# A change to a kernel

A Trainium2 kernel in Tile. Each change is traced through the code before it is run; then its result is given, and at the end why.

## The inputs

From the reference program:

~~~python
D_MODEL = 1024
BATCH = 1
SEQ = 1024
DEPTH = 2
ROPE_THETA = 10000.0
QBLOCK = 128
NORM_EPS = 1e-6
NEG_INF = -1e30
MLA_HEADS = 8
MLA_Q_LORA = 384
MLA_KV_LORA = 256
MLA_NOPE = 64
MLA_ROPE = 32
MLA_V = 64
SWA_HEADS = 8
SWA_KV_HEADS = 2
SWA_HD = 64
SWA_WINDOW = 128
DIFF_HEADS = 4
DIFF_HD = 64
FOX_HEADS = 8
FOX_HD = 64
FORGET_BIAS_MEAN = 3.0
EVEN_WIDTH = MLA_HEADS * MLA_V + SWA_HEADS * SWA_HD
ODD_WIDTH = DIFF_HEADS * 2 * DIFF_HD + FOX_HEADS * FOX_HD
EVEN_SPLITS = [MLA_Q_LORA, MLA_KV_LORA, MLA_ROPE, SWA_HEADS * SWA_HD,
               SWA_KV_HEADS * SWA_HD, SWA_KV_HEADS * SWA_HD, EVEN_WIDTH]
ODD_SPLITS = [DIFF_HEADS * 2 * DIFF_HD, DIFF_HEADS * 2 * DIFF_HD, DIFF_HEADS * 2 * DIFF_HD,
              FOX_HEADS * FOX_HD, FOX_HEADS * FOX_HD, FOX_HEADS * FOX_HD, FOX_HEADS, ODD_WIDTH]
EVEN_IN = sum(EVEN_SPLITS)
ODD_IN = sum(ODD_SPLITS)
kernel_name = 'hybrid_mla_swa_diff_fox_block'
_drawn_inputs = setup_inputs
def setup_inputs(seed: int = 0) -> dict:
    key = jax.random.key(seed)
    ks = jax.random.split(key, 20)
    n_even = (DEPTH + 1) // 2
    n_odd = DEPTH // 2
    def nrm(k, shape, std):
        return std * jax.random.normal(k, shape, jnp.float32)
    return {
        'x': nrm(ks[0], (BATCH, SEQ, D_MODEL), 1.0),
        'c': nrm(ks[1], (BATCH, D_MODEL), 1.0),
        'w_ada': nrm(ks[2], (DEPTH, D_MODEL, 3 * D_MODEL), 0.5 * D_MODEL ** -0.5),
        'b_ada': nrm(ks[3], (DEPTH, 3 * D_MODEL), 0.01),
        'g_pre': 1.0 + nrm(ks[4], (DEPTH, D_MODEL), 0.02),
        'g_post': 1.0 + nrm(ks[5], (DEPTH, D_MODEL), 0.02),
        'ev_w_in': nrm(ks[6], (n_even, D_MODEL, EVEN_IN), D_MODEL ** -0.5),
        'ev_q_norm': 1.0 + nrm(ks[7], (n_even, MLA_Q_LORA), 0.02),
        'ev_kv_norm': 1.0 + nrm(ks[8], (n_even, MLA_KV_LORA), 0.02),
        'ev_w_uq': nrm(ks[9], (n_even, MLA_Q_LORA, MLA_HEADS * (MLA_NOPE + MLA_ROPE)), MLA_Q_LORA ** -0.5),
        'ev_w_ukv': nrm(ks[10], (n_even, MLA_KV_LORA, MLA_HEADS * (MLA_NOPE + MLA_V)), MLA_KV_LORA ** -0.5),
        'ev_sinks': nrm(ks[11], (n_even, SWA_HEADS), 0.5),
        'ev_w_out': nrm(ks[12], (n_even, EVEN_WIDTH, D_MODEL), EVEN_WIDTH ** -0.5),
        'od_w_in': nrm(ks[13], (n_odd, D_MODEL, ODD_IN), D_MODEL ** -0.5),
        'od_forget_bias': FORGET_BIAS_MEAN + nrm(ks[14], (n_odd, FOX_HEADS), 0.5),
        'od_lambda': nrm(ks[15], (n_odd, 4, DIFF_HD), 0.1),
        'od_subln': 1.0 + nrm(ks[16], (n_odd, 2 * DIFF_HD), 0.02),
        'od_w_out': nrm(ks[17], (n_odd, ODD_WIDTH, D_MODEL), ODD_WIDTH ** -0.5),
    }
def setup_inputs(seed=0):
    import zlib
    import numpy as np
    out = dict(_drawn_inputs(seed))
    spreads = {}
    factors = {'b_ada': 3.006,
     'g_pre': 5.278,
     'g_post': 6.526,
     'ev_q_norm': 8.0,
     'ev_kv_norm': 8.0,
     'ev_sinks': 8.0,
     'od_subln': 8.0}
    for name, (base, spread) in spreads.items():
        noise = np.random.default_rng([zlib.crc32(name.encode()), seed]).standard_normal(out[name].shape)
        drawn = base * np.exp(spread * noise) if base else spread * noise
        out[name] = __import__('jax').numpy.asarray(drawn.astype(out[name].dtype))
    for name, factor in factors.items():
        out[name] = (out[name] * factor).astype(out[name].dtype)
    return out
~~~

## The kernel

This version passes the check below. Parts that the changes do not touch are left out, as marked.

~~~python
import math
from contextlib import ExitStack
import numpy as np
import concourse.bass as bass
import concourse.tile as tile
from concourse import mybir
from concourse._compat import with_exitstack
F32 = mybir.dt.float32
F32R = mybir.dt.float32r
I32 = mybir.dt.int32
BF16 = mybir.dt.bfloat16
AF = mybir.ActivationFunctionType
ALU = mybir.AluOpType
PSUM = bass.MemoryType.PSUM
DRAM = bass.MemoryType.DRAM
NEG = -1.0e30
BIG = 3.0e38
EPS = 1e-6
C = 512
LAM_INIT = 0.8 - 0.6 * math.exp(-0.3 * 1)
# ... lines 21 to 27 stand in the diff
        self.sb = ctx.enter_context(tc.tile_pool(name="sb", bufs=1))
        self.ps = ctx.enter_context(tc.tile_pool(name="ps", bufs=1, space=PSUM))
        self.dr = ctx.enter_context(tc.tile_pool(name="dr", bufs=1, space=DRAM))
        self.sb2 = None
        self.BUFS = dict(self.BUFS)
        self.n = 0
        d = lambda name, shape: self.dr.tile(shape, F32, name=name, tag=name)
        self.x1d = d("x1d", [2, 128, 8, C])
        self.ogd = d("ogd", [2, 8, 2, 128, C])
# ... lines 37 to 44 left out
    EARLY = ("h", "wr", "wh", "wl", "t", "x8", "sm", "qk", "g")
    PE = mybir.EngineType.PE
    def t(self, tag, shape, dt=F32, bufs=None, pool=None):
        self.n += 1
        pool = pool or (self.sb if tag in self.EARLY else self.sb2)
        return pool.tile(shape, dt, name=f"{tag}_{self.n}", tag=tag, bufs=bufs or self.BUFS[tag])
    def tmp(self):
        return self.t("t", [128, C])
    def hl(self, tag):
# ... lines 54 to 60 stand in the diff
    def small(self, n=1):
        return self.t("sm", [128, 4])[:, :n]
    def split(self, hi, lo, src, lo_eng=None):
# ... lines 64 to 99 stand in the diff
                    p = self.bank(dense)[:m, :cols]
                    for kc in range(nk):
                        self.kstep(p, w, k0 + kc, src[ch][kc], kc == 0, kc == nk - 1)
                        yield 0.65 * cols / C
                        if kc == 1 and late:
                            late.pop(0)()
                    f = use(ch, p)
                    if f:
                        late.append(f)
            if mark and mark(n):
                yield ("mark", mark(n))
        for f in late:
            f()
    def squares(self, tiles):
        nc = self.nc
        for i, t in enumerate(tiles):
# ... lines 116 to 119 left out
            else:
                nc.vector.tensor_tensor(out=acc, in0=acc, in1=s, op=ALU.add)
        return acc
    def rstd(self, s, n):
        nc = self.nc
        nb = s.shape[-1] // 128
        p = self.psum("pt")
        for b in range(nb):
            nc.tensor.matmul(p[:, b:b + 1], s[:, b * 128:b * 128 + 128], self.ones, start=True, stop=True)
        v, w, y = (self.small(nb) for _ in range(3))
        nc.vector.tensor_scalar(v, p[:, :nb], 1.0 / n, EPS, op0=ALU.mult, op1=ALU.add)
        nc.vector.tensor_scalar(y.bitcast(I32), v.bitcast(I32), -0.5, 1597463007.0, op0=ALU.mult, op1=ALU.add)
        for _ in range(3):
            nc.vector.scalar_tensor_tensor(out=w, in0=v, scalar=-0.5, in1=y, op0=ALU.mult, op1=ALU.mult)
            nc.vector.tensor_tensor(out=w, in0=w, in1=y, op=ALU.mult)
            nc.vector.scalar_tensor_tensor(out=y, in0=w, scalar=1.5, in1=y, op0=ALU.add, op1=ALU.mult)
        r = self.psum("pt")[:, :nb * 128]
# ... lines 137 to 140 left out
    def setup(self):
        nc, I = self.nc, self.I
        self.vecs = self.const("vecs", [128, I["vecs"].shape[1]])
        nc.sync.dma_start(self.vecs, I["vecs"])
# ... lines 145 to 150 left out
        nc.scalar.activation(th, self.v_c, AF.Tanh, scale=0.5)
        nc.vector.tensor_scalar(th, th, 0.5, 0.5, op0=ALU.mult, op1=ALU.add)
# ... lines 153 to 156 left out
        nc.sync.dma_start(self.ident, I["ident"])
    def setup2(self):
        nc, I = self.nc, self.I
        tri = self.tmp()
        nc.sync.dma_start(tri[:, :256], I["masks"])
        self.mask = self.const("mask", [128, 1024], BF16)
        nc.vector.memset(self.mask[:, :896], 0.0)
        nc.vector.tensor_copy(self.mask[:, 896:], tri[:, 128:256])
# ... lines 165 to 171 left out
        nc.sync.dma_start(lp[:, :256], I["lam"])
        l2 = self.t("sm8", [128, 8], bufs=1, pool=self.sb)
        for i in range(2):
# ... lines 175 to 177 left out
            nc.vector.tensor_reduce(out=l2[:, i:i + 1], in_=pr, axis=mybir.AxisListType.X, op=ALU.add)
        nc.scalar.activation(l2[:, 0:2], l2[:, 0:2], AF.Exp)
        self.nlam = self.const("nlam", [128, 1])
        nc.vector.scalar_tensor_tensor(out=self.nlam, in0=l2[:, 1:2], scalar=-LAM_INIT, in1=l2[:, 0:1],
                                       op0=ALU.add, op1=ALU.subtract)
# ... lines 183 to 186 left out
        nc.sync.dma_start(self.rc, I["rc"])
        nc.sync.dma_start(self.rs, I["rs"])
    def ada(self, l, w, tiles, a, raw, quick=False, direct=8):
        nc = self.nc
        n = 128 * len(tiles)
        a = a[:, :n]
        rest = []
        for kc in range(8):
            r = raw()[:, :n]
            nc.sync.dma_start(r, w(kc))
            if kc >= direct:
                rest.append(r)
            elif kc and (quick or quick is None and kc % 2):
                nc.vector.scalar_tensor_tensor(out=a, in0=r, scalar=self.sc[:, kc:kc + 1], in1=a,
                                               op0=ALU.mult, op1=ALU.add)
            else:
                nc.scalar.activation(r if kc else a, r, AF.Copy, scale=self.sc[:, kc:kc + 1])
                if kc:
                    nc.gpsimd.tensor_tensor(out=a, in0=a, in1=r, op=ALU.add)
            yield 1.0
        with self.tc.high_priority(offset=60 if quick else 0):
            self.mod_tiles(l, tiles, a, rest, direct)
    def mod_tiles(self, l, tiles, a, rest, direct):
        nc = self.nc
        p = self.psum("pt")
        for j in range(len(tiles)):
            parts = [(r, self.sc[:, direct + i:direct + i + 1]) for i, r in enumerate(rest)] + [(a, self.ones)]
            for i, (r, f) in enumerate(parts):
                nc.tensor.matmul(p[:, j:j + 1], r[:, j * 128:j * 128 + 128], f, start=(i == 0), stop=(i == len(parts) - 1))
        runs = []
        for j, t in enumerate(tiles):
            if runs and t == runs[-1][1] + runs[-1][2] and t % 8:
                runs[-1][2] += 1
            else:
                runs.append([j, t, 1])
        for j, t, n in runs:
            m = self.mod[l][:, t:t + n]
            nc.vector.tensor_tensor(out=m, in0=p[:, j:j + n], in1=self.v_bada[:, l * 24 + t:l * 24 + t + n], op=ALU.add)
            if t // 8 == 1:
                nc.vector.scalar_tensor_tensor(out=m, in0=m, scalar=1.0, in1=self.v_gpre[:, l * 8 + t - 8:l * 8 + t - 8 + n],
                                               op0=ALU.add, op1=ALU.mult)
            elif t // 8 == 2:
# ... lines 229 to 239 stand in the diff
        nc.vector.scalar_tensor_tensor(out=x, in0=x, scalar=a, in1=r, op0=ALU.mult, op1=ALU.mult)
        hi, lo = self.hl("h")
        if kc % 2:
            nc.scalar.activation(x, x, AF.Identity, bias=b)
            self.split(hi, lo, x, nc.gpsimd)
        else:
            nc.scalar.activation(hi, x, AF.Identity, bias=b)
            nc.vector.scalar_tensor_tensor(out=lo, in0=x, scalar=b, in1=hi.bitcast(F32),
                                           op0=ALU.add, op1=ALU.subtract)
        return hi, lo
    def rope(self, p, ch):
        nc = self.nc
        cs = slice(ch * C, ch * C + C)
# ... lines 253 to 259 left out
        nc.vector.tensor_tensor(out=z, in0=z, in1=s, op=ALU.add)
        return z
    def gate(self, p, dst):
        nc = self.nc
        th = self.tmp()
        nc.scalar.activation(th, p, AF.Tanh, scale=0.5)
        nc.vector.scalar_tensor_tensor(out=dst, in0=th, scalar=1.0, in1=p, op0=ALU.add, op1=ALU.mult)
# ... lines 267 to 273 stand in the diff
        return z
    def turn_tokens(self, z):
        nc = self.nc
        pt = self.psum("pt")
        for i in range(4):
            nc.tensor.transpose(pt[:, i * 128:i * 128 + 128], z[:, i * 128:i * 128 + 128], self.ident)
        return pt
    def v_split(self, src, ch, V, heads, eng):
        nc = self.nc
        src = src.rearrange("p (b h d) -> p b h d", b=4, h=heads)
        hi = V[:, ch * 4:ch * 4 + 4, :, 0, :]
        lo = V[:, ch * 4:ch * 4 + 4, :, 1, :]
        for h in range(heads):
            self.split(hi[:, :, h], lo[:, :, h], src[:, :, h], eng)
    @staticmethod
    def rows(hh):
        return slice(64 * hh, 64 * hh + 64), slice(64 - 64 * hh, 128 - 64 * hh)
    def stack_q(self, src):
        nc = self.nc
        out = []
        for hh in range(2):
            r, s = self.rows(hh)
            Q = self.t("qk", [128, C], F32R)
            nc.scalar.activation(Q[r], src[r], AF.Copy)
            nc.vector.tensor_tensor(out=Q[s], in0=src[r], in1=Q[r].bitcast(F32), op=ALU.subtract)
            out.append((Q, Q[r]))
        return out
    def stack_k(self, src):
        nc = self.nc
        out = []
        L = self.t("qk", [128, C], F32R)
        for hh in range(2):
            r, s = self.rows(hh)
            K = self.t("qk", [128, C], F32R)
            nc.scalar.activation(K[r], src[r], AF.Copy)
            nc.sync.dma_start(K[s].bitcast(F32), K[r].bitcast(F32))
            nc.vector.tensor_tensor(out=L[r], in0=src[r], in1=K[r].bitcast(F32), op=ALU.subtract)
            out.append((K, L[r]))
        return out
    def scores(self, qs, ks, i, keys, S, causal=False):
# ... lines 314 to 318 left out
        while k0 < k1:
            e = min(k1, (k0 // 4 + 1) * 4)
            w = (e - k0) * 128
            s = slice((k0 % 4) * 128, (k0 % 4) * 128 + w)
            dst = S[:, o:o + w]
            more = causal and e == k1
            for n, (a, k) in enumerate(zip(q, ks[k0 // 4])):
                nc.tensor.matmul(dst, a, k[:, s], start=(n == 0), stop=(n == len(q) - 1 and not more))
            o += w
            k0 = e
            if more:
                nc.tensor.matmul(S[:, o - 128:o], self.identb, self.mask[:, 896:], start=False, stop=True)
    def room(self, alloc, j, share=0):
        tiles = {}
        def get(e):
            k = 0 if j < share else e
            if k not in tiles:
                tiles[k] = alloc()
            return tiles[k][:, e * C:e * C + C] if j < share else tiles[k]
        return get
# ... lines 339 to 347 stand in the diff
        r = self.small()
        nc.vector.reciprocal(r, l)
        nc.vector.tensor_scalar(P[:, :n], P[:, :n], r, None, op0=ALU.mult)
    def turn(self, blocks):
        nc = self.nc
        pt = self.psum("pt")
        for n, b in enumerate(blocks):
            nc.tensor.transpose(pt[:, n * 128:n * 128 + 128], b, self.ident)
        w = 128 * len(blocks)
        hi, lo = self.t("pt_h", [128, C], F32R), self.t("pt_l", [128, C], F32R)
        self.split(hi[:, :w], lo[:, :w], pt[:, :w])
        return hi, lo
    def pv64(self, o, V, h, kb, hi, lo, cols, qcols, start, stop):
        nc = self.nc
        w = V[:, kb, h].rearrange("p a d -> p (a d)")
        nc.tensor.matmul(o[:, qcols], w, hi[:, cols], start=start, stop=False)
        nc.tensor.matmul(o[:, qcols], w, lo[:, cols], start=False, stop=stop)
    def pv128(self, o, V, h, kb, hi, lo, cols, qcols, start, stop):
        nc = self.nc
        nc.tensor.matmul(o[:, qcols], V[:, kb, 0, 0], hi[:, cols], start=start, stop=False)
        nc.tensor.matmul(o[:, qcols], V[:, kb, 0, 0], lo[:, cols], start=False, stop=False)
        nc.tensor.matmul(o[:, qcols], V[:, kb, 0, 1], hi[:, cols], start=False, stop=stop)
    def causal_groups(self, j, Ps, o, pv, cost, V, h):
        def group(g):
# ... lines 372 to 376 left out
            def acc(hl):
                hi, lo = hl
                pv(o(), V(), h, k0, hi, lo, slice(0, 256), slice(0, 256), g == 0, False)
                if last:
                    pv(o(), V(), h, k1, hi, lo, slice(256, 384), slice(128, 256), False, True)
                else:
                    pv(o(), V(), h, k1, hi, lo, slice(256, 512), slice(0, 256), False, False)
            return turn, 0.109 * n, acc, cost * n
        return [group(g) for g in range(j + 1)]
    def finish64(self, o, h, g, dst):
        nc = self.nc
        t = self.tmp()
        r = slice(64 * h, 64 * h + 64)
        q = slice(64 - 64 * h, 128 - 64 * h)
        nc.scalar.activation(t[r], o[q], AF.Copy)
        nc.vector.tensor_tensor(out=t[r], in0=o[r], in1=t[r], op=ALU.add)
        nc.gpsimd.tensor_tensor(out=t[r], in0=t[r], in1=g[r], op=ALU.mult)
        nc.sync.dma_start(dst[r], t[r])
    def causal_items(self, c, h, scores, cost, add, scale, V, done, unit):
# ... lines 396 to 402 stand in the diff
                scores(i, S)
                l, _ = self.soft(S, n, add(n), scale, P)
                self.normalise(P, l, n)
                Ps[e] = P
            def get(jj=j % 2):
                if not o:
                    o.append(self.psum("o"))
                return o[0][:, jj * 256:jj * 256 + 256]
            yield ([(lambda i=i, e=e, f=s_op: f(i, e), cost * (i + 1)) for e, i in enumerate((2 * j, 2 * j + 1))],
                   self.causal_groups(j, Ps, get, self.pv64, 0.109, V, h),
                   (lambda: done(o[0])) if j % 2 else None, 2, unit)
    def pipe(self, items):
# ... lines 415 to 418 left out
        def fetch():
            for x in items:
                if isinstance(x[0], str):
                    yield x
                else:
                    queue.append([list(x[0])] + list(x[1:]))
                    return
        yield from fetch()
# ... lines 427 to 430 left out
        while queue:
            cur = queue[0]
            G, unit = cur[1], cur[4]
            for gi, (turn, tc_, acc, ac) in enumerate(G):
                while len(queue) < cur[3] + 1:
                    n = len(queue)
                    yield from fetch()
# ... lines 438 to 441 left out
                while late:
                    f = late.pop(0)()
                    if f:
                        late.append(f)
                        break
                ahead = [q for q in queue[1:cur[3] + 1] if q[0]]
                n = sum(len(q[0]) for q in ahead)
                for _ in range(-(-n // max(1, len(G) - gi - 1))):
                    q = next(q for q in ahead if q[0])
# ... lines 451 to 453 left out
                if prev:
                    yield from prev()
                def prev(acc=acc, st=st, ac=ac * unit, end=cur[2] if gi == len(G) - 1 else None):
                    acc(st)
                    if end:
                        f = end()
                        if isinstance(f, tuple):
                            yield f
                        elif f:
                            late.append(f)
                    yield ac
            queue.pop(0)
        yield from prev()
        while late:
# ... lines 468 to 474 left out
    def load_v(self, n):
        V = self.t("v", [128, 8, 2, 2, 64], F32R)
        for ch in range(2):
# ... lines 478 to 481 left out
    def even_first(self, h, tables):
        nc, I = self.nc, self.I
        cn, kn = [[], []], [[], []]
        sq, rq, rk = {}, {}, {}
        def keep(i, n, g, dst, rs):
            def use(ch, p):
                hi, lo = self.hl("qk")
# ... lines 489 to 501 left out
        def kr(ch, p):
            mc, _ = tables
# ... lines 504 to 511 left out
        def qrope(w):
            def use(ch, p):
# ... lines 514 to 518 left out
                if w == 1:
# ... lines 520 to 526 left out
                    nc.vector.tensor_tensor(out=zb, in0=zb, in1=t0, op=ALU.add)
# ... lines 528 to 542 left out
        w, wl = I["wev"], I["wl"]
        hh = {0: h[0], 1: h[1]}
        full = lambda n, use: (w[n], 8, 128, [(0, 8, hh, use)])
        jobs = [full(10 + i, keep(i, 3, self.v_qn, cn, rq)) for i in range(3)]
        jobs += [full(13 + i, keep(i, 2, self.v_kvn, kn, rk)) for i in range(2)]
        jobs += [full(15, kr)]
        jobs += [self.gate_job(h, 16 + u, u) for u in range(2)]
        cc, kk = {0: cn[0], 1: cn[1]}, {0: kn[0], 1: kn[1]}
        jobs += [(I["wqr"], 6, 128, [(3 * i, 3, cc, qrope(i)) for i in range(2)])]
        for u in range(4):
            jobs += [(wl[u], 7, 128, [(0, 3, cc, to(self.qd[u], rq)), (3, 2, kk, to(self.kd[u], rk)), (5, 2, kk, v(u))])]
        return jobs
    def gate_job(self, h, wn, n):
# ... lines 556 to 559 left out
        return (self.I["wev"][wn], 8, 128, [(0, 8, {0: h[0], 1: h[1]}, use)])
    def load_latent(self, u, hh, c):
        nc = self.nc
        hd = 2 * u + hh
        cs = slice(c * C, c * C + C)
        out = []
        both = self.t("x8", [128, 1024])
        for n, parts in enumerate(([(0, 64, self.qd[u, 64 * hh:64 * hh + 64, cs])] +
                      [(64 + 16 * e, 80 + 16 * e, self.qrd[e, 16 * hd:16 * hd + 16, cs]) for e in range(2)],
                      [(0, 64, self.kd[u, 64 * hh:64 * hh + 64, cs]), (64, 96, self.krd[:, cs])])):
            raw = both[:, n * C:n * C + C]
            hi, lo = (t[:96] for t in self.hl("qk"))
            for a, b, d in parts:
                nc.sync.dma_start(raw[a:b], d)
            self.split(hi, lo, raw[:96], nc.gpsimd)
            out.append((hi, lo))
        (qh, ql), (kh, kl) = out
        return (qh, ql, qh), (kh, kh, kl)
    def latent_items(self):
        nxt = self.load_latent(0, 0, 0)
        Vn = self.load_v(0)
        for hd in range(8):
            u, hh = divmod(hd, 2)
            qs, ks = {}, {}
            if hh == 0:
                yield ("need", f"g{u}")
                V = Vn
                g = [self.load_gate(u, c) for c in range(2)]
            for c in range(2):
                qs[c], ks[c] = nxt
                if (hd, c) != (7, 1):
                    nxt = self.load_latent(*divmod(hd + c, 2), 1 - c)
                if c and hh and hd < 7:
                    Vn = self.load_v(u + 1)
                yield from self.causal_items(c, hh, lambda i, S, q=qs, k=ks: self.scores(q, k, i, (0, i + 1), S=S), 0.162,
                                             lambda n: self.mask[:, 1024 - n:], SC96, lambda V=V: V,
                                             lambda o, u=u, c=c, hh=hh, g=g: self.finish64(o, hh, g[c], self.ogd[0, u, c]),
                                             1 / 130)
    def load_twice(self, n, c, hh, lo):
        nc = self.nc
        r, s = self.rows(hh)
        z = self.tmp()
        for a in (r, s):
            nc.sync.dma_start(z[a], self.wd[n, c, r])
        Z = self.t("qk", [128, C], F32R)
        nc.scalar.activation(Z, z, AF.Copy)
        nc.vector.tensor_tensor(out=lo[r] if lo is not None else Z[s], in0=z[s] if lo is None else z[r],
                                in1=(Z[s] if lo is None else Z[r]).bitcast(F32), op=ALU.subtract)
        return Z, (Z if lo is None else lo)[r]
    def window_items(self):
        yield ("need", "kv")
        ks = [[], []]
        for c in range(2):
            L = self.t("qk", [128, C], F32R)
            for hh in range(2):
                ks[hh].append(self.load_twice(0, c, hh, L))
        V = self.load_v(4)
# ... lines 617 to 619 left out
        nxt = self.load_twice(1, 0, 0, None)
        for n, (c, u, hh) in enumerate(order):
            q, gn = nxt, g
            yield self.window_item(u, c, hh, {c: q}, ks[hh], V, gn)
            if n + 1 < len(order):
# ... lines 625 to 628 left out
                nxt = self.load_twice(1 + u, c, hh, None)
    def window_item(self, u, c, hh, qs, ks, V, g):
# ... lines 631 to 634 left out
        def s_op():
            S = self.psum("S")
            P = self.t("p", [128, 1024])
            nm, l = self.small(4), self.small(4)
            parts = [(256 * n + (0 if c or n else 128), 256 * n + 256) for n in range(4)]
            for n, (a, b) in enumerate(parts):
                i = 4 * c + n
                self.scores(qs, ks, i, (max(i - 1, 0), i + 1), S=S[:, a:b])
            for n, (a, b) in enumerate(parts):
                nc.vector.tensor_tensor_reduce(out=S[:, a:b], in0=S[:, a:b], in1=self.smask[:, 256 - b + a:],
                                               scale=-SC64, scalar=nsink, op0=ALU.add, op1=ALU.min,
                                               accum_out=nm[:, n:n + 1])
            for n, (a, b) in enumerate(parts):
                nc.scalar.activation(P[:, a:b], S[:, a:b], AF.Exp, bias=nm[:, n:n + 1], scale=-1.0,
                                     accum_out=l[:, n:n + 1])
            e, rr = self.small(4), self.small(4)
            nc.scalar.activation(e, nm, AF.Exp, bias=sink)
            nc.vector.tensor_tensor(out=l, in0=l, in1=e, op=ALU.add)
            nc.vector.reciprocal(rr, l)
            for n, (a, b) in enumerate(parts):
                nc.vector.tensor_scalar(P[:, a:b], P[:, a:b], rr[:, n:n + 1], None, op0=ALU.mult)
            st["P"] = P
        def group(jj):
            j = 2 * c + jj
            def turn():
                b = lambda n: st["P"][:, (4 * jj + n) * 128:(4 * jj + n) * 128 + 128]
                return self.turn([b(1), b(2), b(3)] + ([b(0)] if j else []))
            def acc(hl):
                hi, lo = hl
                if jj == 0:
                    st["o"] = self.psum("o")
                o = st["o"][:, jj * 256:jj * 256 + 256]
                self.pv64(o, V, hh, 2 * j, hi, lo, slice(0, 256), slice(0, 256), True, False)
# ... lines 668 to 671 left out
        def done():
            self.finish64(st["o"], hh, g, self.ogd[0, 4 + u, c])
            return ("mark", "window0") if (u, hh, c) == (3, 1, 0) else None
        return [(s_op, 0.9)], [group(0), group(1)], done, 2, (1 / 21 if c else 1 / 130)
    def odd_unit(self, u, h):
        nc, I = self.nc, self.I
# ... lines 678 to 684 left out
        def qk(name):
# ... lines 686 to 688 left out
        def v(ch, p):
            if ch == 0:
                st["V"] = self.t("v", [128, 8, heads, 2, 128 // heads], F32R)
            z, V = self.copied(p), st["V"]
# ... lines 693 to 698 left out
        first = (0, 4, 8, 24) if diff else (12, 16, 20, 28)
        jobs = [lambda chs, f=f, use=use: (I["wod"][f + e], 8, 128, [(0, 8, {c: h[c] for c in chs}, use)])
                for f, use in zip(first, (qk("q"), qk("k"), v, g))]
        return jobs, lambda: (self.diff_items if diff else self.forget_items)(u, st)
    def diff_items(self, u, st):
        nc = self.nc
        for c in range(2):
            o = []
            for j in (2 * c, 2 * c + 1):
                Ps, maps = {}, {}
                S_, P_ = ([self.room(f, j) for _ in range(2)]
                          for f in (lambda: self.psum("S"), lambda: self.t("p", [128, 1024])))
                def s_op(e, i, m, Ps=Ps, maps=maps, S_=S_, P_=P_):
                    n = 128 * (i + 1)
                    S, P = S_[m](e), P_[m](e)
                    self.scores([a[m] for a in st["q"][:i // 4 + 1]], [a[m] for a in st["k"][:i // 4 + 1]], i, (0, i + 1),
                                S=S)
                    l, _ = self.soft(S, n, self.mask[:, 1024 - n:], SC64, P)
# ... lines 717 to 731 left out
                def done(c=c, o=o):
                    z, s = self.tmp(), self.tmp()
                    nc.scalar.activation(z, o[0], AF.Copy)
                    nc.scalar.activation(s, z, AF.Square)
                    def later():
                        r = self.rstd(s, 128)
                        nc.vector.scalar_tensor_tensor(out=z, in0=z, scalar=self.subl, in1=r, op0=ALU.mult, op1=ALU.mult)
                        nc.gpsimd.tensor_tensor(out=z, in0=z, in1=st["g"][c], op=ALU.mult)
                        nc.sync.dma_start(self.ogd[1, u, c], z)
                    return later
                yield ([(lambda e=e, i=i, m=m, f=s_op: f(e, i, m), 0.108 * (i + 1))
                        for e, i in enumerate((2 * j, 2 * j + 1)) for m in range(2)],
                       self.causal_groups(j, Ps, get, self.pv128, 0.162, lambda: st["V"], 0),
                       done if j % 2 else None, 1, 1 / 17.5)
    def forget_sums(self, h):
# ... lines 747 to 749 left out
        def use(ch, p):
            z, a, f = self.tmp()[:8], self.tmp()[:8], self.tmp()[:8]
            nc.scalar.activation(z, p, AF.Identity, bias=self.v_fb[:8])
            nc.scalar.activation(a, z, AF.Abs)
            nc.scalar.activation(a, a, AF.Tanh, scale=0.5)
            nc.vector.tensor_scalar(a, a, 0.5, 0.5, op0=ALU.mult, op1=ALU.add)
            nc.scalar.activation(a, a, AF.Ln)
            nc.vector.scalar_tensor_tensor(out=z, in0=z, scalar=0.0, in1=a, op0=ALU.min, op1=ALU.add)
            nc.vector.memset(a, 1.0)
            nc.vector.tensor_tensor_scan(f, a, z, 0.0 if ch == 0 else last, op0=ALU.mult, op1=ALU.add)
# ... lines 760 to 763 left out
        return (self.I["wff"], 8, 8, [(0, 8, {0: h[0], 1: h[1]}, use)])
    def forget_items(self, u, st):
        nc = self.nc
        fb = []
        for hh in range(2):
            t = self.t("x8", [128, 1024])
            hd = 2 * (u - 4) + hh
            nc.sync.dma_start(t, self.fd[hd:hd + 1, :].to_broadcast([128, 1024]))
            fb.append(t)
        for c in range(2):
            for hh in range(2):
                def scores(i, S, hh=hh):
                    self.scores([a[hh] for a in st["q"][:i // 4 + 1]], [a[hh] for a in st["k"][:i // 4 + 1]], i,
                                (0, i + 1), causal=True, S=S)
                def done(o, c=c, hh=hh):
                    self.finish64(o, hh, st["g"][c], self.ogd[1, u, c])
                    return ("mark", "odd0") if (u, c, hh) == (7, 0, 1) else None
                yield from self.causal_items(c, hh, scores, 0.108, lambda n, f=fb[hh]: f[:, :n], SC64, lambda: st["V"], done,
                                             1 / 23)
    def odd_items(self, units):
        for u, (_, make) in enumerate(units):
            yield ("need", f"u{u}")
            yield from make()
            yield ("mark", f"a{u}")
    def mix_out(self, l, ch, dense, needs={}, parts=1):
# ... lines 789 to 791 left out
        def raws(u):
            if ch == 0:
                z = self.t("h", [128, C])
            elif l == 0 or u < 4:
                tag, n = ("x8", 2) if l == 0 else ("v", 4)
# ... lines 797 to 801 left out
            nc.sync.dma_start(z, self.ogd[l, u, ch])
            return z
        for u in range(8):
            if u in needs:
                yield ("need", needs[u])
            hi, lo = self.hl("h")
            self.split(hi, lo, raws(u))
# ... lines 809 to 818 stand in the diff
            return kept[ft]
        for part in range(parts):
            ys = {}
            acc = self.t("qk", [128, C])[:, :n]
            cols = slice(part * n, part * n + n)
            order = range(8)[::-1 if part else 1]
            def use(i, p, ys=ys, acc=acc, order=order):
                y = self.t("qk", [128, C])[:, :n]
                nc.scalar.activation(y, p, AF.Copy, scale=self.mod[l][:, 16 + i:17 + i])
                s = self.tmp()[:, :n] if ys else acc
                nc.scalar.activation(s, p, AF.Square, scale=0.5)
                if ys:
                    (nc.vector if dense or len(ys) == 7 else nc.gpsimd).tensor_tensor(out=acc, in0=acc, in1=s, op=ALU.add)
# ... lines 832 to 850 stand in the diff
        return ys
    @staticmethod
    def drain(g):
        for _ in g:
            pass
    @staticmethod
    def weave(main, fill):
        marks = set()
        side = [[main, 0.0], [fill, 0.0]]
        def step(k):
            x = next(side[k][0], None)
            if x is None:
# ... lines 863 to 865 left out
            elif x[0] == "mark":
                marks.add(x[1])
            else:
                while x[1] not in marks:
                    assert side[1 - k][0] is not None, x
                    step(1 - k)
        while side[0][0] or side[1][0]:
            live = [k for k in range(2) if side[k][0]]
            step(min(live, key=lambda k: side[k][1]))
    @staticmethod
    def scaled(g, f):
# ... lines 877 to 889 stand in the diff
        self.mod = [self.const(f"mod{l}", [128, 24]) for l in range(2)]
        h = [[], []]
        tables = []
        first = self.even_first(h, tables)
        self.outs = {}
        with self.tc.tile_pool(name="early", bufs=1) as early:
            xs = [[], []]
            def load_x(ch):
                for kc in range(8):
                    x = self.t("t" if (ch, kc) == (1, 7) else "h", [128, C])
                    nc.sync.dma_start(x, I["x"][ch, :, kc])
                    xs[ch].append(x)
            raw = lambda: self.t("raw", [128, C], bufs=10, pool=early)
# ... lines 903 to 905 left out
            K = 5
            done = [0] * K
            for q in range(4):
# ... lines 909 to 912 left out
                self.drain(self.ada(0, lambda kc: I["wadaa"][q, kc], tiles, self.t("acc", [128, C], bufs=2, pool=early), raw, True, (8, 8, 8, 8)[q]))
                for j in first[len(ws):min(K, 2 * q + 2)]:
                    ws.append(self.weight(j[0], 8, 128, early if len(ws) > 1 else None))
                    banks.append(self.bank(True))
                with self.tc.high_priority(offset=60):
                    for kc in (2 * q, 2 * q + 1):
                        h[0].append(self.pre_norm(0, kc, xs[0][kc], r))
                for n, (w, p) in enumerate(zip(ws, banks)):
                    for k in range(done[n], 2 * q + 2):
                        self.kstep(p, w, k, h[0][k], k == 0, k == 7)
                    done[n] = 2 * q + 2
            for name in ("mc", "ms"):
                tables.append(self.t("x8", [128, 1024]))
                nc.sync.dma_start(tables[-1], I[name])
            late = [first[n][3][0][3](0, banks[n]) for n in range(K)]
            for kc in range(8):
                h[1].append(self.pre_norm(0, kc, xs[1][kc], r1))
            for n in range(K):
                p = self.bank(True)
                for k in range(8):
                    self.kstep(p, ws[n], k, h[1][k], k == 0, k == 7)
                late.append(first[n][3][0][3](1, p))
            for f in late:
                if f:
                    f()
            self.setup2()
# ... lines 939 to 945 stand in the diff
            return use
        def v(ch, p):
            z = self.copied(p)
            return lambda: self.spill(self.turn_tokens(z), self.vd[4, ch])
        hh = {0: h[0], 1: h[1]}
        full = lambda n, use: (I["wev"][n], 8, 128, [(0, 8, hh, use)])
        def fill():
            yield ("mark", "g0")
            yield ("mark", "g1")
            jobs = [(full(1, v), None), (full(0, ropes(0)), "kv"), (self.gate_job(h, 18, 2), "g2")]
            for u in range(4):
# ... lines 957 to 964 stand in the diff
            win = self.window_items()
            for x in self.latent_items():
                yield x
                if isinstance(x[0], str):
                    continue
                n += 1
                if n >= 16 and n % 2 == 0 and n < 32:
# ... lines 972 to 975 left out
            yield from win
        self.weave(self.pipe(main()), fill())
        h = [[], []]
        def to_odd(ch):
            ys = self.residual(0, ch, 0, 1, I["x"], self.x1d)
            r = self.copied(self.rstd(self.squares(ys), 1024))
            for kc, y in enumerate(ys):
                h[ch].append(self.pre_norm(1, kc, y, r))
        second = self.mix_out(0, 1, True)
        next(second)
        to_odd(0)
        self.drain(second)
        to_odd(1)
        units = [self.odd_unit(u, h) for u in range(8)]
        units[3][0].append(lambda chs: self.forget_sums(h))
        j0, j1 = units[0][0], units[1][0]
        self.drain(self.project([j([0]) for j in j0 + j1], dense=True))
        self.drain(self.project([j([1]) for j in j0], dense=True))
        def fill_odd():
            yield ("mark", "u0")
            for u in range(1, 8):
                if u > 1:
                    yield ("need", f"a{u - 2}")
                jobs = [j([0, 1]) for j in units[u][0]]
                if u == 1:
                    jobs = [j([1]) for j in j1]
                yield from self.scaled(self.project(jobs), 1 / (0.65 * sum(len(j[3][0][2]) * 8 for j in jobs)))
                yield ("mark", f"u{u}")
            yield from self.scaled(self.mix_out(1, 0, False, {0: "a6", 7: "odd0"}), 1 / 41.6)
        self.weave(self.pipe(self.odd_items(units)), fill_odd())
        second = self.mix_out(1, 1, True, parts=2)
# ... lines 1007 to 1013 stand in the diff
                self.residual(1, 1, part, 2, self.x1d, self.out)
VECS = [("c", 8), ("bada", 48), ("gpre", 16), ("gpost", 16), ("qn", 3), ("kvn", 2), ("subln", 1), ("fb", 1),
        ("sinks", 8)]
@with_exitstack
def trunk_kernel(ctx: ExitStack, tc: tile.TileContext, I, out):
    Trunk(ctx, tc, I, out).run()
def _tiles(w, cols):
    K = w.shape[0]
    w = w[:, cols].reshape(K // 128, 128, len(cols) // 128, 128)
# ... lines 1023 to 1030 left out
def _layout(i):
# ... lines 1032 to 1037 left out
    out["wadab"] = np.stack([wada[0, :, :, 2], wada[1, :, :, 0], wada[1, :, :, 1], wada[1, :, :, 2]])
    out["wadab"] = np.ascontiguousarray(out["wadab"].reshape(4, 8, 128, 2, 512).transpose(0, 3, 1, 2, 4)).reshape(8, 8, 128, 512)
# ... lines 1040 to 1049 left out
    out["vecs"] = np.ascontiguousarray(np.concatenate([vec[n] for n, _ in VECS], axis=1))
    r = np.arange
    ab, ba = np.concatenate([r(640, 656), r(656, 672)]), np.concatenate([r(656, 672), r(640, 656)])
    pair = r(512).reshape(2, 4, 64).transpose(1, 0, 2).ravel()
    cols = np.concatenate([r(1184, 1312), r(1312, 1440), 672 + pair, 1440 + 512 + pair,
                           r(0, 384), r(384, 640), ab, ab, ab, ba, r(1440, 1440 + 512)])
    out["wev"] = _tiles(np.asarray(i["ev_w_in"])[0], cols)
# ... lines 1057 to 1061 left out
    out["wl"] = np.concatenate([uq[:4], ukv[:4], ukv[4:]], axis=2)
# ... lines 1063 to 1066 left out
    wo = np.asarray(i["ev_w_out"])[0][np.concatenate([r(512), 512 + pair])]
# ... lines 1068 to 1095 left out
~~~

## The check

Each version is built for the chip and then run in the instruction-level simulator with its race detector on. The run must end, and the outputs must be finite and agree with the reference within bounds. A version can fail by a data race, a semaphore race, a deadlock, NaN or inf, wrong values, a read of memory that it has not written, or a refusal by the build. The simulator fills memory that was never written with NaN and refuses most reads of bytes that still belong to an earlier tile. Tile gives a tile its slot at its first write; tiles of one tag take their slots in the order in which the code first writes them, while other ready work may be reordered; a deadlock over slots is found when the kernel is built. The race detector takes semaphore waits and drains, with what follows from them, as order. Queue order serves between TensorE's matmuls and transposes, except in the row-tile case below; on another engine it does not order a compute instruction's write after an earlier compute instruction's read, whatever the distance. It also counts as data races, when nothing orders them, two engines on one PSUM bank and 32-partition quadrant, reads included; two matmuls from different row tiles of one tiling mode into one bank and quadrant; and two Pool instructions in which different Q7 cores both read or both write the same 16 partitions, the cores being counted from each operand's start partition. A wait on an engine's compute instruction covers its earlier compute instructions. Most reads of SBUF or PSUM bytes last written under another tensor's name are refused, padding included.

## Change 1, to the kernel above

~~~diff
--- before.py
+++ after.py
@@ -21,7 +21,7 @@
 SC64 = 64 ** -0.5
 SC96 = 96 ** -0.5
 class Trunk:
-    BUFS = dict(h=32, wr=2, wh=2, wl=2, ad=2, wx=6, qk=20, v=2, p=5, pt_h=2, pt_l=2, g=4, t=8, x8=2, sm=24)
+    BUFS = dict(h=32, wr=2, wh=2, wl=2, wx=6, qk=20, v=2, p=5, pt_h=2, pt_l=2, g=4, t=8, x8=2, sm=24)
     def __init__(self, ctx, tc, I, out):
         self.tc, self.nc, self.I, self.out = tc, tc.nc, I, out
         self.ctx = ctx
@@ -54,7 +54,7 @@
         return self.t(tag, [128, C], F32R), self.t(tag, [128, C], F32R)
     def const(self, name, shape, dt=F32):
         return self.sb.tile(shape, dt, name=name, tag=name, bufs=1)
-    PS = dict(S=2, pt=1, pj=2, o=1)
+    PS = dict(S=1, pt=2, pj=2, o=2)
     def psum(self, tag):
         self.n += 1
         return self.ps.tile([128, 1024 if tag == "S" else C], F32, name=f"{tag}_{self.n}", tag=tag, bufs=self.PS[tag])
@@ -64,36 +64,44 @@
         nc = self.nc
         nc.scalar.activation(hi, src, AF.Copy)
         (lo_eng or nc.vector).tensor_tensor(out=lo, in0=src, in1=hi.bitcast(F32), op=ALU.subtract)
-    def weight(self, ap, nk, m=128, pool=None):
-        nc = self.nc
-        tags = ("wh", "wl") if pool is None else ("wx", "wx")
+    def weight(self, ap, nk, m=128, pool=None, tags=None, eng=None):
+        nc = self.nc
+        tags = tags or (("wh", "wl") if pool is None else ("wx", "wx"))
         hi, lo = (self.t(g, [128, 8, 128], F32R, pool=pool) for g in tags)
         raw = self.t("wr", [128, 8, 128])[:, :nk, :m]
         nc.sync.dma_start(raw, ap)
-        self.split(hi[:, :nk, :m], lo[:, :nk, :m], raw, nc.gpsimd)
+        for k in range(0, nk, 4):
+            s = slice(k, min(nk, k + 4))
+            self.split(hi[:, s, :m], lo[:, s, :m], raw[:, s], eng or nc.gpsimd)
         return hi, lo
     def bank(self, dense):
         if not dense:
             return self.psum("pj")
-        self.turn_of = (self.turn_of + 1) % 3
+        self.turn_of = (self.turn_of + 1) % 5
         if self.turn_of == 0:
             self.pair = self.psum("S")
-        return self.psum("pj") if self.turn_of == 2 else self.pair[:, self.turn_of * C:self.turn_of * C + C]
-    turn_of = 2
+        if self.turn_of < 2:
+            return self.pair[:, self.turn_of * C:self.turn_of * C + C]
+        return self.psum("o" if self.turn_of == 3 else "pj")
+    turn_of = -1
     def kstep(self, p, w, k, h, first, last):
         nc = self.nc
         nc.tensor.matmul(p, w[0][:, k, :p.shape[0]], h[0], start=first, stop=False)
         nc.tensor.matmul(p, w[0][:, k, :p.shape[0]], h[1], start=False, stop=False)
         nc.tensor.matmul(p, w[1][:, k, :p.shape[0]], h[0], start=False, stop=last)
-    def project(self, jobs, dense=False, mark=None, load=None):
+    def project(self, jobs, dense=False, mark=None, load=None, deep=0):
         jobs = list(jobs)
-        load = load or (lambda j: self.weight(j[0], j[1], j[2]))
-        nxt = load(jobs[0])
+        self.turn_of = -1
+        load = load or (lambda j, tags: self.weight(j[0], j[1], j[2], tags=tags))
+        ready = []
+        def ahead(n):
+            while len(ready) <= min(n, len(jobs) - 1):
+                k = len(ready)
+                ready.append(load(jobs[k], ("p", "p") if deep and k % 2 else None))
         late = []
         for n, (_, _, m, parts, *_) in enumerate(jobs):
-            w = nxt
-            if n + 1 < len(jobs):
-                nxt = load(jobs[n + 1])
+            ahead(n + 1 + deep)
+            w = ready[n]
             for k0, nk, src, use in parts:
                 for ch in src:
                     cols = src[ch][0][0].shape[-1]
@@ -229,11 +237,13 @@
                 g = self.v_gpost[:, l * 8 + t - 16:l * 8 + t - 16 + n]
                 nc.vector.scalar_tensor_tensor(out=m, in0=m, scalar=0.5, in1=g, op0=ALU.mult, op1=ALU.mult)
     def ada_behind(self):
-        slot = lambda: self.t("ad", [128, C])
+        ring, sums = self.t("v", [128, 4, C]), self.t("p", [128, 2, C])
+        raws = (ring[:, i % 4] for i in range(64))
         for n in range(8):
             l, lo = ((0, 16), (1, 0), (1, 8), (1, 16))[n // 2]
             lo += 4 * (n % 2)
-            yield from self.ada(l, lambda kc: self.I["wadab"][n, kc], range(lo, lo + 4), slot(), slot, True)
+            yield from self.ada(l, lambda kc: self.I["wadab"][n, kc], range(lo, lo + 4), sums[:, n % 2],
+                                lambda: next(raws), True)
     def pre_norm(self, l, kc, x, r):
         nc = self.nc
         b, a = self.mod[l][:, kc:kc + 1], self.mod[l][:, 8 + kc:9 + kc]
@@ -267,7 +277,7 @@
     def spill(self, src, dst):
         z = self.tmp()
         self.nc.scalar.activation(z, src, AF.Copy)
-        self.nc.sync.dma_start(dst, z)
+        self.nc.scalar.dma_start(dst, z)
     def copied(self, p, z=None):
         z = self.tmp()[:, :p.shape[-1]] if z is None else z
         self.nc.scalar.activation(z, p, AF.Copy)
@@ -339,9 +349,9 @@
     def soft(self, S, n, add, scale, P, init=BIG):
         nc = self.nc
         nm, l = self.small(), self.small()
-        nc.vector.tensor_tensor_reduce(out=S[:, :n], in0=S[:, :n], in1=add, scale=-scale, scalar=init,
+        nc.vector.tensor_tensor_reduce(out=P[:, :n], in0=S[:, :n], in1=add, scale=-scale, scalar=init,
                                        op0=ALU.add, op1=ALU.min, accum_out=nm)
-        nc.scalar.activation(P[:, :n], S[:, :n], AF.Exp, bias=nm, scale=-1.0, accum_out=l)
+        nc.scalar.activation(P[:, :n], P[:, :n], AF.Exp, bias=nm, scale=-1.0, accum_out=l)
         return l, nm
     def normalise(self, P, l, n):
         nc = self.nc
@@ -396,7 +406,7 @@
         o = []
         for j in (2 * c, 2 * c + 1):
             Ps = {}
-            S_, P_ = self.room(lambda: self.psum("S"), j), self.room(lambda: self.t("p", [128, 1024]), j, 2)
+            S_, P_ = self.room(lambda: self.psum("S"), j, 2), self.room(lambda: self.t("p", [128, 1024]), j, 2)
             def s_op(i, e, Ps=Ps, S_=S_, P_=P_):
                 n = 128 * (i + 1)
                 S, P = S_(e), P_(e)
@@ -809,10 +819,10 @@
             src.append((hi, lo))
         n = C // parts
         kept = {}
-        def load(j):
+        def load(j, tags):
             ft = j[4]
             if ft not in kept:
-                w = self.weight(j[0], 8, 128, self.end if parts > 1 and 2 <= ft < 7 else None)
+                w = self.weight(j[0], 8, 128, self.end if parts > 1 and (2 <= ft < 7 or part) else None, tags, nc.vector if parts > 1 else nc.gpsimd)
                 if parts == 1 or ft < 2:
                     return w
                 kept[ft] = w
@@ -832,19 +842,22 @@
                 ys[i] = y
             part_src = [(hi[:, cols], lo[:, cols]) for hi, lo in src]
             yield from self.project([(self.I["wout"][l, ft], 8, 128, [(0, 8, {ft: part_src}, use)], ft) for ft in order],
-                                    dense, load=load)
+                                    dense, load=load, deep=int(dense and l == 0))
             self.outs[l, ch, part] = [ys[ft] for ft in range(8)], acc
     def residual(self, l, ch, part, parts, xin, xout):
         nc = self.nc
         ys, acc = self.outs[l, ch, part]
         n = C // parts
         cols = slice(part * n, part * n + n)
+        tag, w = ("x8", 1024) if l == 0 else ("h", C)
+        m = w // n
         r = self.copied(self.rstd(acc, 1024))
         for ft, y in enumerate(ys):
-            if ft % 2 == 0:
-                xx = self.t("x8", [128, 1024])[:, :2 * n].rearrange("p (a t) -> p a t", a=2)
-                nc.sync.dma_start(xx, xin[ch, :, ft:ft + 2, cols])
-            x = xx[:, ft % 2]
+            at = ft % m
+            if at == 0:
+                xx = self.t(tag, [128, m * n]).rearrange("p (a t) -> p a t", t=n)
+                nc.sync.dma_start(xx, xin[ch, :, ft:ft + m, cols])
+            x = xx[:, at]
             nc.vector.tensor_tensor(out=y, in0=y, in1=r, op=ALU.mult)
             (nc.gpsimd if ft % 2 else nc.vector).tensor_tensor(out=y, in0=y, in1=x, op=ALU.add)
             nc.sync.dma_start(xout[ch, :, ft, cols], y)
@@ -877,13 +890,14 @@
         for x in g:
             yield x * f if isinstance(x, float) else x
     @staticmethod
-    def both(a, b, every):
+    def both(a, b, rate):
         n = 0
         for c in a:
             yield c
-            n += 1
-            if n % every == 0:
+            n += rate
+            while n >= 1:
                 next(b, None)
+                n -= 1
     def run(self):
         nc, I = self.nc, self.I
         self.setup()
@@ -939,7 +953,8 @@
         ctx = ExitStack()
         self.sb2 = ctx.enter_context(self.tc.tile_pool(name="sb2", bufs=1))
         behind = self.ada_behind()
-        self.drain(self.both(self.project(first[K:], dense=True), behind, 6))
+        self.drain(self.both(self.project(first[K:], dense=True, deep=1), behind, 0.56))
+        self.drain(behind)
         def ropes(n):
             def use(ch, p):
                 nc.sync.dma_start(self.wd[n, ch], self.rope(p, ch))
@@ -957,8 +972,7 @@
                 jobs += [(full(2 + u, ropes(1 + u)), None), (self.gate_job(h, 6 + u, 4 + u), f"q{u}")]
                 if u == 0:
                     jobs.append((self.gate_job(h, 19, 3), "g3"))
-            yield from self.scaled(self.both(self.project([j for j, _ in jobs], mark=lambda n: jobs[n][1]), behind, 3), 1 / 125)
-            self.drain(behind)
+            yield from self.scaled(self.project([j for j, _ in jobs], mark=lambda n: jobs[n][1]), 1 / 135)
             yield from self.scaled(self.mix_out(0, 0, False, {4: "window0"}), 1 / 41.6)
         def main():
             n = 0
@@ -1007,7 +1021,7 @@
         next(second)
         ctx.close()
         with self.tc.tile_pool(name="end", bufs=1) as self.end:
-            self.BUFS["wx"] = 10
+            self.BUFS["wx"] = 12
             self.residual(1, 0, 0, 1, self.x1d, self.out)
             self.drain(second)
             for part in range(2):
~~~

### Trace

1. Inventory in diff order.
 - `BUFS` drops `ad`.
 - `PS` becomes S=1, pt=2, pj=2, o=2.
 - `weight` gains `tags` and `eng` and splits in 4-chunk pieces.
 - `bank` cycles over five: two halves of S, pj, o, pj.
 - `project` resets `turn_of` and preloads through `ready`. With `deep`, odd jobs go to tag `p`.
 - `ada_behind` takes one `v` tile as a four-place ring and one `p` tile for sums.
 - `spill` issues its DMA from ACT.
 - `soft` writes P instead of S.
 - `causal_items` shares one S tile for j<2.
 - `mix_out`'s `load` takes tags and sends part 1's new weights to `self.end`.
 - `residual` uses `x8` or `h`.
 - `both` takes a rate. `behind` is drained before `fill`. `wx` becomes 12.

2. PSUM size. S is [128,1024] F32, 4 KiB, two banks. The total is 1·2 + 2 + 2 + 2 = 8 banks, which is the 8 × 2 KiB that the Trainium skill gives per partition. It was 4+1+2+1 = 8 before. It fits exactly.

3. Banks in the early phase. `turn_of` starts at -1, so the five `banks.append(self.bank(True))` give S low, S high, pj, o, pj. All five are live together and need S 1, pj 2, o 1. The second round starts at turn 0 with a new S tile, so banks 0 and 1 must have been released.
 The uses `first[n][3][0][3](0, banks[n])` are called before that round; the closures in `late` run after it. Could such a closure still read `p`? The body of `keep` is partly left out. In the old rotation the second round went pj, then a third S tile with S=2, which already needed banks 0 and 1 released by the code before it. The new need for pj rests on the same `use` function, so one bank is treated like another. No cycle shows.

4. Banks in `project`. Resetting to -1 makes the next dense chunk take a new S tile; a half-used old pair just ends. The only dense generators left suspended are the two `second` ones. What runs between `next(second)` and the drain is `residual`, `rstd` and `pre_norm`, which use `pt`. No other `project` alters `turn_of` meanwhile. The fills use `dense=False`, hence only `pj`.

5. Shared S with one slot. In `causal_items`, j=0 has i=0,1 and n=128,256; j=1 has i=2,3 and n=384,512. Each half holds at most 512 columns, one bank, and starts on a bank edge. For j=2, i=4,5 gives n up to 768 and `room` returns a separate full tile.
 Question: can another S tile be first written between e=0 and e=1 of a shared tile? That could deadlock, since the shared tile is not released until e=1. `pipe` takes `next(q for q in ahead if q[0])`, the first item with work left, so one item's operations finish before the next item's start. `fetch` may yield to the fill in between, but the fill takes pj and pt. No foreign S intervenes.

6. S and P slots together. S is released once the reduce has read it, and the reduce needs a P slot (p=5). With `cur[3]` = 2, three items of two P tiles make six, so the sixth waits for the current item's last `turn`. Does that turn need a later S? It transposes the current item's own P tiles into `pt` and splits them to `pt_h`/`pt_l`; neither depends on a later S or P. Ready work may be scheduled past a tile waiting for its slot, and only same-tag order is kept. There is no cycle. Lines 427-430 and 451-453 are left out.

7. `soft` operands. `out=P[:, :n], in0=S[:, :n], in1=add`: one PSUM input, one SBUF input (mask or `fb`), SBUF output. The Trainium skill allows a VectorE instruction at most one tensor input from PSUM, so this holds. The Exp then reads and writes the same P elements, all written by the reduce. The values are those S held before.

8. `ada_behind`. The ring is [128,4,512] F32, 8 KiB; V is 8·2·2·64·4 = 8 KiB, so the slot does not grow. `sums` is 4 KiB, the size of `p`. `raws` yields 64 slices, and 8 values of n times 8 kc take exactly 64. At kc=4 the DMA overwrites slice 0, read at kc=0; Tile tracks that access to the same tile. n=2 reuses `sums[:, 0]` after n=0's `mod_tiles` matmuls, tracked likewise. At kc=0 ACT writes `a` before any accumulation.

9. `deep=1` on tag `p`. First trip: jobs 0, 1, 2 are loaded, job 1 into two `p` tiles. At n=1 job 3 takes two more; with `sums` that is five, the limit. At n=3 job 5 loads and job 1's matmuls are already emitted, so its slots free. The last trips stop at `len(jobs) - 1`. For `wh`/`wl`, jobs 0 and 2 hold both slots and job 4 is loaded at n=2, after job 0.
 A weight is 8·128·4 = 4 KiB, the `p` slot size. The rate 0.56 over 16+32+12+56 = 116 yields gives about 64 steps, and `self.drain(behind)` completes the rest. Ring and sums are finished before `load_v` or `soft` asks for slots.

10. `weight` pieces. nk=8 gives 0-4 and 4-8; nk=7 gives 0-4 and 4-7; nk=6 gives 0-4 and 4-6. Every k that `kstep` reads is written. VectorE is legal for the SBUF subtraction.

11. `mix_out` part 2. `next(second)` loads only ft 0 and 1 with part 0, so the conditional never touches `self.end` before the pool exists. Inside, ft 2 to 6 take 10 `wx` tiles; ft 7 stays in `wh`/`wl`. Part 1 goes 7 down to 0: ft 1 takes slots 11 and 12, and ft 0 is loaded at n=6, when ft 6 to 2 have been used, so two slots free up. No deadlock.

12. Space for 12 `wx` tiles: 12·4096 = 49152 bytes. `sb2` is v 16384 + p 20480 + pt_h and pt_l 8192 = 45056, so `end` exceeds it. The `early` pool, over the same `sb`, printed: raw 10·2048 + acc 2·2048 + wx 6·4096 = 49152. That equals `end`, and it fitted.

13. `residual`. For l=1, parts=1, n=512, m=1: an `h` tile [128,1,512], loaded each ft. For parts=2, n=256, m=2: [128,2,256], loaded on even ft. Both are 2 KiB. `second` holds 16 of 32 `h` slots, so 16 remain. For l=0, m=2 in `x8`, as before. The `x1d` read is of a Tile DRAM tile, so it is ordered.

14. `spill` from ACT is a plain HWDGE copy, legal by the Trainium skill; z is a tile, so the DMA waits for the activation. The mods from `behind` are complete before `mix_out(0, 0)` uses column 16 on.

15. Weighing. No certain or likely fault was found. The riskiest new access is the shared single S tile, closed by the in-order selection `next(q for q in ahead if q[0])`; the tightest space is `end`, closed by the equal size of `early`. A slot deadlock through left-out lines would be the most likely failure. The forecast is a pass.

Verdict before the run: it passes the check (chance of passing: 85 in 100).

### Result

The version produced NaN or inf.

~~~text
NonfiniteError: ogd_64 has 32768 nan elements, 50%
~~~

## Trying a fix

The message counts 32768 NaN, 50%, hence a 65536-element piece of `ogd`: `raws` reads [128, 512], and one `finish64` writes 64·512 = 32768. In `mix_out(0, 0, ...)` only `u` = 4 waits, for "window0"; tiles 0 to 3 are read on pace alone. The twelve fill jobs cost 12·2·8·0.65 = 124.8. Change 1 scales them by `1 / 135` instead of `1 / 125`, so the fill reaches those reads at 0.924 instead of 0.998, likely before head 7 (`u` = 3, `hh` = 1) has finished `c` = 0. A read emitted before its write has no dependency and finds NaN. The repair must gate the latent reads. The last chunk-0 window item likely follows that head, so its mark covers them; restoring 125 would only move a pace. The odd `mix_out` already waits at 0 and 7.

~~~diff
--- before.py
+++ after.py
@@ -974,5 +974,5 @@
                     jobs.append((self.gate_job(h, 19, 3), "g3"))
             yield from self.scaled(self.project([j for j, _ in jobs], mark=lambda n: jobs[n][1]), 1 / 135)
-            yield from self.scaled(self.mix_out(0, 0, False, {4: "window0"}), 1 / 41.6)
+            yield from self.scaled(self.mix_out(0, 0, False, {0: "window0"}), 1 / 41.6)
         def main():
             n = 0
~~~

With the wait at 0, every `ogd[0, u, 0]` read is emitted after the last chunk-0 window item's `finish64`, and the pipe finishes items in order, so head 7's rows are written first. All marks that the main side needs come from projections before `mix_out`, so the wait cannot close a cycle. No tile or slot count changes. What remains is the left-out window order and a second fault hidden behind the NaN in the odd half. Chance of passing: 84 in 100.

The patched version passed the check.

The pass confirms that the missing order before the `ogd` reads was the fault, and the patch cures it; the patched version was not run on a chip. Pacing at `1 / 135` stays, and what is given up is that tiles 0 to 3 may be emitted before the chunk-0 windows end. A mark per latent pair, returned by `done` in `latent_items`, would be tighter. That "window0" follows head 7 is a guess at the left-out window order.

## Why change 1 failed

Tile orders the accesses to one tile as the code emits them, though it may reorder independent work, so a read emitted first gets no wait on a later write. Before the change only timing protected these reads: main's items carry 1/130, and by estimate the last c=0 finish lies near 0.94, parts of `pipe` and `weave` being left out. A chip would be harmed too, reading stale HBM bytes (not run).

The trace in hindsight. No step visited `1 / 135`. Step 1 leaves the rescaling out of its inventory, although the diff prints `1 / 125` becoming `1 / 135` on the generator directly ahead of `self.mix_out(0, 0, False, {4: "window0"})`. Step 14 looked at that very call but checked only that the mods were ready, not who writes `ogd[0, u, 0]` for u below 4. Step 13 checked the `x1d` DRAM reads and skipped the `ogd` ones. Its reason, that a read of a Tile DRAM tile is ordered, holds only where the write is emitted first, as `to_odd` does for `x1d`.

It was thereby assumed that main had emitted every latent store before the fill arrived. Multiplying out the jobs would have put the start about 7% earlier than before, and raised the question of which stores fall in that gap.

The counts rechecked in steps 2, 9 and 11 (banks, 116 yields, `wx` slots) stand. Step 6 overcounts for `latent_items`: `self.room(lambda: self.t("p", [128, 1024]), j, 2)` gives the items of j=0 and 1 one shared P tile each and only j=2 and 3 take two, so three consecutive items there need at most five P tiles, not six (in `forget_items`, where the j=2 and 3 items of both `hh` follow each other, six is right); this has no part in the failure.

To carry over. When a change alters the cost scale of interleaved generators, list every scratch read on one side that the other side writes, and check that something fixed in the code, such as a `need`/`mark` pair or a drain, and not the pace alone, puts the write first in emission order.
